# A change to a kernel

A Trainium2 kernel in raw Bass. Each change is traced through the code before it is run; then its result is given, and at the end why.

## The inputs

From the reference program:

~~~python
D_MODEL = 1024
BATCH = 1
SEQ = 256
DEPTH = 2
PLE_DIM = 256
ROPE_THETA = 10000.0
EPS = 1e-6
NEG_INF = -1e30
HEAD_DIM = 64
A_HEADS = 8
A_KV_GROUPS = 2
A_CMP_LEN = 32
A_CMP_STRIDE = 16
A_CMP_HIDDEN = 256
A_SEL_LEN = 64
A_TOPK = 16
A_WINDOW = 512
A_Q_CHUNK = 128
A_FORCE_BONUS = 1e4
B_HEADS = 8
B_KV_HEADS = 2
B_WINDOW = 128
B_BLOCK = 128
C_HEADS = 8
C_Q_RANK = 256
C_KV_RANK = 256
C_NOPE = 64
C_ROPE = 32
C_V = 64
C_Q_BLOCK = 128
D_FF = int(math.ceil(8 * D_MODEL / 3 / 256)) * 256
A_Q = A_HEADS * HEAD_DIM
A_KV = A_KV_GROUPS * HEAD_DIM
A_GATES = A_HEADS * 3
B_Q = B_HEADS * HEAD_DIM
B_KV = B_KV_HEADS * HEAD_DIM
IN_SIZES = (A_Q, A_KV, A_KV, A_KV, A_KV, A_KV, A_KV, A_GATES, B_Q, B_KV, B_KV, C_Q_RANK, C_KV_RANK, C_ROPE)
IN_COLS = sum(IN_SIZES)
A_OUT = A_HEADS * HEAD_DIM
B_OUT = B_HEADS * HEAD_DIM
C_OUT = C_HEADS * C_V
MEM_LEN = 256
CONV_WIDTH = 4
SSD_D_INNER = D_MODEL
SSD_HEAD_DIM = 64
SSD_HEADS = SSD_D_INNER // SSD_HEAD_DIM
SSD_GROUPS = 2
def setup_inputs(seed=0):
    out = dict(first_inputs(seed))
    for name, value in second_inputs(seed + 1).items():
        if name != "x":
            out[name + "_2"] = value
    return out
def setup_inputs(seed=0):
    import zlib
    import numpy as np
    out = dict(_drawn_inputs(seed))
    spreads = {}
    factors = {'a_cmp_pos_k': 5.27,
     'b_sinks': 5.005,
     'c_q_norm': 5.286,
     'c_kv_norm': 3.265,
     'ple_norm': 3.438,
     'norm_xattn_2': 8.0,
     'norm_mem_2': 8.0,
     'norm_ffn_2': 7.651,
     'norm_final_2': 8.698,
     'ssd_conv_b_2': 3.256,
     'ssd_norm_2': 4.419,
     'ml_conv_b_2': 4.407,
     'ml_i_bias_2': 64.0,
     'ml_norm_2': 7.428,
     'hgrn_lb_logits_2': 8.0,
     'hgrn_norm_2': 6.205}
    for name, (base, spread) in spreads.items():
        noise = np.random.default_rng([zlib.crc32(name.encode()), seed]).standard_normal(out[name].shape)
        drawn = base * np.exp(spread * noise) if base else spread * noise
        out[name] = __import__('jax').numpy.asarray(drawn.astype(out[name].dtype))
    for name, factor in factors.items():
        out[name] = (out[name] * factor).astype(out[name].dtype)
    return out
~~~

## The kernel

This version passes the check below. Parts that the changes do not touch are left out, as marked.

~~~python
from contextlib import ExitStack, contextmanager
import numpy as np
import concourse.bass as bass
from concourse import mybir
F32 = mybir.dt.float32
F32R = mybir.dt.float32r
I32 = mybir.dt.int32
U32 = mybir.dt.uint32
ALU = mybir.AluOpType
ACT = mybir.ActivationFunctionType
AX = mybir.AxisListType.X
P = 128
D = 1024
KT = D // P
T = 256
MT = T // P
# ... lines 17 to 19 left out
HD = 64
BLK = 512
CHUNK_BLOCKS = 4
CHUNK = BLK * CHUNK_BLOCKS
ARENA = 28600
SLOTS = 8
N_CMP = (T - 32) // 16 + 1
D_FF = 2816
FF_T = D_FF // P
# ... lines 29 to 35 left out
GROUPS = MT * SLOTS_PER_TOKEN // PER_GROUP
# ... lines 37 to 40 left out
    at, out = 0, {}
# ... lines 42 to 63 left out
CHUNKS_1 = sum(chunks_of(k, n) for _, k, n in STREAM_1)
# ... lines 65 to 67 left out
def bc(ap, shape):
    return ap.to_broadcast(list(shape))
class Chain:
    def __init__(self, eng, sem):
        self.eng, self.sem, self.n = eng, sem, 0
# ... lines 73 to 81 left out
    def __init__(self, k, n, chunk0, group0):
        self.k, self.n, self.chunk0, self.group0 = k, n, chunk0, group0
# ... lines 84 to 87 left out
    def __init__(self, k, ph, start, without=0):
        self.k, self.ph = k, ph
        self.first, self.last = ph.first_chunk, k.next_chunk - without
        self.done = {"high": self.first, "low": self.first}
        self.high, self.end = k.at_parts(start, self.HIGH_SLOTS, CHUNK)
# ... lines 93 to 103 left out
        whole = k.ring[:, v % SLOTS, :]
        dve.tensor_tensor(k.ring_low[v % SLOTS], whole, self.high[:, c % self.HIGH_SLOTS, :].bitcast(F32), ALU.subtract
                          ).then_inc(self.ph.sem("chunk_split"), 1)
    def first_high(self, act, count):
        for v in range(self.done["high"], self.first + count):
            self.chunk_high(act, v)
        self.done["high"] = max(self.done["high"], self.first + count)
    def first_low(self, dve, count):
        for v in range(self.done["low"], self.first + count):
            self.chunk_low(dve, v)
        self.done["low"] = max(self.done["low"], self.first + count)
    def high_for(self, act, lin, n, ahead=2):
        for v in self.upto("high", lin, n, ahead):
            self.chunk_high(act, v)
    def low_for(self, dve, lin, n, ahead=2):
        for v in self.upto("low", lin, n, ahead):
            self.chunk_low(dve, v)
    def upto(self, part, lin, n, ahead):
        end = min(lin.chunk0 + -(-(n + 1) * lin.k // CHUNK_BLOCKS) + ahead, self.last)
        begin, self.done[part] = self.done[part], max(end, self.done[part])
        return range(begin, end)
    def parts(self, v, block):
        cols = slice(block % CHUNK_BLOCKS * BLK, (block % CHUNK_BLOCKS + 1) * BLK)
        return (self.high[:, (v - self.first) % self.HIGH_SLOTS, cols], self.k.ring_low[v % SLOTS][:, cols])
class Operand:
    def __init__(self, ph, name, whole, high, low):
        self.whole, self.parts = whole, (high, low)
        self.high_ready, self.split_ready = ph.sem(name + "_high"), ph.sem(name + "_split")
    def make_high(self, act):
        act.activation(self.parts[0], self.whole, ACT.Copy).then_inc(self.high_ready, 1)
    def make_low(self, dve):
        dve.wait_ge(self.high_ready, 1)
        dve.tensor_tensor(self.parts[1], self.whole, self.parts[0].bitcast(F32), ALU.subtract).then_inc(self.split_ready, 1)
    def wait(self, pe):
        pe.wait_ge(self.split_ready, 1)
        return self.parts
class Phase:
    def __init__(self, kern, name, stack):
        self.kern, self.name, self.stack, self.sems = kern, name, stack, {}
        self.first_chunk, self.groups = kern.next_chunk, 0
    def sem(self, what):
        if what not in self.sems:
            self.sems[what] = self.kern.nc.alloc_semaphore(name=f"{self.name}_{what}_{self.kern.n_phases}")
        return self.sems[what]
    def linear(self, name, grouped=True):
# ... lines 149 to 151 left out
        lin = Linear(kt, n, k.next_chunk, self.groups)
# ... lines 153 to 157 left out
class Kernel:
    def __init__(self, nc, dram, stack):
        self.nc, self.dram, self.stack = nc, dram, stack
        self.n_phases = self.n_parts = 0
        self.stream, self.stream_at, self.next_chunk = STREAM_1, 0, 0
        self.layer = None
        self.cleared = []
        def sb(name, shape, dt=F32):
            return stack.enter_context(nc.sbuf_tensor(name, shape, dt))
# ... lines 167 to 172 left out
        self.par = sb("par", [P, PAR_W])
        self.gain_row = sb("gain_row", [P, D])
        self.ident = sb("ident", [P, P])
        self.ones = sb("ones", [P, P])
# ... lines 177 to 184 left out
        self.stat = sb("stat", [P, 8, 64])
# ... lines 186 to 189 left out
        self.hT_low = self.parts("hT_low", hT_offset, KT, T)[:]
        self.ps = stack.enter_context(nc.psum_tensor("ps", [P, 8, BLK], F32))
# ... lines 192 to 196 left out
    def at_parts(self, start, *shape):
        self.n_parts += 1
        end = start + int(np.prod(shape))
        assert end <= ARENA, (start, shape)
        return self.parts(f"parts{self.n_parts}", self.arena_offset + 4 * start, *shape)[:], end
# ... lines 202 to 210 left out
    def p1(self, name, n=None):
        a, w = P1[name]
        v = self.par[:, a:a + w]
        return v if n is None else v.rearrange("p (a b) -> p a b", a=n)
# ... lines 215 to 219 left out
    def phase(self, name):
        with ExitStack() as stack:
            ph = Phase(self, name, stack)
            yield ph
        self.n_phases += 1
    @contextmanager
    def engines(self, ph):
# ... lines 227 to 234 left out
    def uses_before(self, v):
        s = v % SLOTS
        if self.layer is not None:
            return self.layer * USES_1[s] + v // SLOTS
        return (DEPTH * USES_1[s] if self.stream is STREAM_2 else 0) + v // SLOTS
# ... lines 240 to 247 stand in the diff
                if a < CHUNKS_1:
                    source, uses = self.layer * CHUNKS_1 + a, self.uses_before(a)
                elif a >= VIRTUAL_1:
                    source, uses = (self.layer + 1) * CHUNKS_1 + (a - VIRTUAL_1), (self.layer + 1) * USES_1[s]
                else:
                    continue
            elif a < CHUNKS_2:
                source, uses = DEPTH * CHUNKS_1 + a, self.uses_before(a)
            else:
                continue
# ... lines 258 to 281 stand in the diff
            v = lin.chunk0 + block // CHUNK_BLOCKS
            if split:
                if block % CHUNK_BLOCKS == 0:
                    pe.wait_ge(ph.sem("chunk_split"), v - split.first + 1)
                high, low = split.parts(v, block)
# ... lines 287 to 306 left out
        last.then_inc(ph.sem("pair_done"), 1)
    def linear_piece(self, pe, ph, lin, xT, split, n, ks, fs, turned, done):
        g = lin.group0 + n
        pair = g % 2
        if g >= 2 and ks[0] == 0 and fs[0] == 0:
            pe.wait_ge(ph.sem(f"pair_free{pair}"), g // 2)
        frees = fs[-1] == 3
        for k in ks:
            if turned is not None:
                pe.wait_ge(turned.split_ready, k + 1)
            block = n * lin.k + k
            v = lin.chunk0 + block // CHUNK_BLOCKS
            pe.wait_ge(ph.sem("chunk_split"), v - split.first + 1)
            high, low = split.parts(v, block)
# ... lines 321 to 328 left out
            last.then_inc(ph.sem("pair_done" if done else "half_done"), 1)
    def take(self, eng, ph, lin, n, release=True):
        g = lin.group0 + n
        eng.wait_ge(ph.sem("pair_done"), g + 1)
        block = n * lin.k + lin.k - 1
        if release and lin.chunk_ends(block):
            eng.sem_inc(self.ring_free[(lin.chunk0 + block // CHUNK_BLOCKS) % SLOTS], 1)
        pair = g % 2
        return self.ps[:, 2 * pair:2 * pair + 2, :], ph.sem(f"pair_free{pair}")
    def keep_busy(self, pe, bank, count):
        for _ in range(count):
            pe.matmul(self.ps[:, bank, 0:2 * P], self.ident[:], self.causal[:], start=True, stop=True)
# ... lines 341 to 348 left out
    def turned(self, eng, ph, name, i, banks):
        eng.wait_ge(ph.sem(f"{name}_turned"), i + 1)
        return self.ps[:, banks[i % len(banks)], :]
    def root_table(self, act):
        act.activation(self.unit[:, 1:2], self.unit[:, 0:1], ACT.Sqrt)
    def rstd_vector_before(self, dve, ph, link, ss, ms, width, tag=""):
        ins = dve.tensor_scalar(ms, ss, 1.0 / width, EPS, ALU.mult, ALU.add)
        ins.then_inc(ph.sem("mean_ready" + tag), 1)
    def rstd_scalar(self, act, ph, link, ms, y, tag="", turn=1):
        act.wait_ge(ph.sem("mean_ready" + tag), turn)
        act.activation(y, ms, ACT.Sqrt).then_inc(ph.sem("rough_ready" + tag), 1)
    def rstd_vector_after(self, dve, ph, link, ms, y, t, tag="", turn=1):
# ... lines 361 to 366 left out
class Turned:
    def __init__(self, ph, sources, parts, diag=None, tag="mix_"):
        self.kern, self.sources, self.high, self.low, self.diag = ph.kern, sources, parts[0], parts[1], diag
        self.groups = len(sources) * KT // 2
        self.turned, self.high_ready, self.split_ready = (ph.sem(tag + what) for what in ("turned", "high_ready", "split_ready"))
        self.diag_ready = ph.sem(tag + "diag_ready") if diag is not None else None
    def bank(self, i):
        return self.kern.ps[:, 4 + i // 2 % 4, (i % 2) * T:(i % 2 + 1) * T]
    def turn(self, pe):
# ... lines 376 to 379 left out
        for j in range(self.groups):
            if j >= 4:
                pe.wait_ge(self.split_ready, 2 * (j - 4) + 2)
# ... lines 383 to 390 left out
            last.then_inc(self.turned, 1)
    def make_high(self, act):
        for i in range(2 * self.groups):
            act.wait_ge(self.turned, i // 2 + 1)
            gain = self.sources[i // KT][1]
            act.activation(self.high[:, i, :], self.bank(i), ACT.Copy, scale=gain[:, i % KT:i % KT + 1]).then_inc(self.high_ready, 1)
    def make_low(self, dve):
        for i in range(2 * self.groups):
            dve.wait_ge(self.high_ready, 2 * (i // 2) + 2)
            gain = self.sources[i // KT][1]
            dve.scalar_tensor_tensor(out=self.low[:, i, :], in0=self.bank(i), scalar=gain[:, i % KT:i % KT + 1],
                                     in1=self.high[:, i, :].bitcast(F32), op0=ALU.mult, op1=ALU.subtract).then_inc(self.split_ready, 1)
class Norm(Turned):
    def __init__(self, ph, x, gain, parts, diag, junk=None, tag="norm_", stat=0):
        super().__init__(ph, [(x, gain)], parts, diag[:, 0:MT * P].rearrange("p (m t) -> p m t", m=MT), tag)
        self.ph, self.x, self.tag = ph, x, tag
        flat = lambda a: self.kern.ps[:, a:a + 2, :].rearrange("p a b -> p (a b)")
        self.junk = junk or (flat(0), flat(2))
        self.ss, self.ms, self.y, self.t = (self.kern.stat[:, i, stat:stat + MT] for i in range(4))
        self.squares_summed = ph.sem(tag + "squares_summed")
    def squares(self, act):
        act.activation(self.junk[0], self.x[:, 0, :], ACT.Square, accum_out=self.ss[:, 0:1]).then_inc(self.squares_summed, 1)
        self.kern.rstd_scalar(act, self.ph, None, self.ms, self.y, self.tag)
    def statistics(self, dve, link):
        link(dve.tensor_tensor_reduce(self.junk[1], self.x[:, 1, :], self.x[:, 1, :], 1.0, 0.0, ALU.mult, ALU.add, self.ss[:, 1:2]))
        dve.wait_ge(self.squares_summed, 1)
        self.kern.rstd_vector_before(dve, self.ph, link, self.ss, self.ms, D, self.tag)
# ... lines 418 to 423 stand in the diff
        junk, _ = k.at(0, 2, D)
        with k.engines(ph) as block:
            @block.scalar
            def _(act):
                act.activation(junk[:, 0, :], k.x[:, 0, :], ACT.Square, accum_out=ss[:, 0:1]).then_inc(ph.sem("squares_summed"), 1)
                k.rstd_scalar(act, ph, None, ms, y)
            @block.vector
            def _(dve):
                link = Chain(dve, ph.sem("dve_chain"))
                link(dve.tensor_tensor_reduce(junk[:, 1, :], k.x[:, 1, :], k.x[:, 1, :], 1.0, 0.0, ALU.mult, ALU.add, ss[:, 1:2]))
                dve.wait_ge(ph.sem("squares_summed"), 1)
# ... lines 435 to 439 left out
def constants_phase(k):
    with k.phase("constants") as ph:
# ... lines 442 to 451 left out
        with k.engines(ph) as block:
            @block.sync
            def _(sp):
                sp.dma_start(posi, k.dram["positions"]).then_inc(ph.sem("positions_loaded"), 16)
                sp.dma_start(freq, k.dram["freq"]).then_inc(ph.sem("freq_loaded"), 16)
                sp.dma_start(k.x[:], k.dram["x"]).then_inc(ph.sem("x_loaded"), 16)
                sp.dma_start(k.par[:], k.dram["params"][0]).then_inc(ph.sem("par_loaded"), 16)
                for s in range(SLOTS):
                    sp.dma_start(k.ring[:, s, :], k.dram["stream"][s]).then_inc(k.ring_full[s], 16)
                sp.wait_ge(ph.sem("x_loaded"), 16)
                sp.wait_ge(ph.sem("par_loaded"), 16)
# ... lines 463 to 486 left out
                link = Chain(dve, ph.sem("dve_chain"))
# ... lines 488 to 506 left out
            def _(act):
                act.wait_ge(ph.sem("angles_ready"), 1)
                act.activation(k.rope[:, 0], red, ACT.Sin)
                act.activation(k.rope[:, 1], ang, ACT.Sin)
                act.wait_ge(ph.sem("unit_set"), 1)
                k.root_table(act)
def rotate(dve, link, x, out, cos, sin, t1, t2):
    _, mt, heads, width = x.shape
    half = width // 2
# ... lines 516 to 524 left out
class Tiles1:
    def __init__(self, k):
        a = 0
        self.gT, a = k.at(a, 24, T)
# ... lines 529 to 535 left out
        self.sgate, a = k.at(a, MT, 24)
        self.x_high, b = k.at_parts(a, KT, T)
        self.x_low, b = k.at_parts(b, KT, T)
        self.kcmpT, a = k.at(a, N_CMP)
        self.vcmp, a = k.at(a, 2, HD)
# ... lines 541 to 547 stand in the diff
        self.t1, a = k.at(a, MT, 8, 32)
        self.t2, a = k.at(a, MT, 8, 32)
        self.project_end = a
        self.qcT, a = k.at(shared, 8, T)
        self.kcT, a = k.at(a, 8, T)
# ... lines 553 to 568 left out
        self.merged_low, _ = k.at_parts(shared, KT, T)
        self.mergedT, a = k.at(shared, KT, T)
        self.tmp, a = k.at(a, 4, T)
        self.branch_end = a
        self.merged_high, _ = k.at_parts(0, KT, T)
        self.heads_high, b = k.at_parts(24 * T, 3, 4, T)
        assert b <= shared - 3 * 4 * T
def project_phase(k, z):
    with k.phase("project") as ph:
        lins = [ph.linear(n) for n in ("rot0", "rot1", "rot2", "values", "latents")]
        gates = ph.linear("gates")
# ... lines 580 to 582 left out
        parts = (z.x_high, z.x_low)
        split = Split(k, ph, z.project_end)
        norm = Norm(ph, k.x, k.p1("mix_norm"), parts, z.rot[:, 0].rearrange("p j h d -> p (j h d)"))
        with k.engines(ph) as block:
            @block.sync
            def _(sp):
                k.load_ahead(sp, ph)
                if k.layer == 0:
                    sp.dma_start(k.gain_row[:], k.dram["gain_rows"][0]).then_inc(ph.sem("gain_loaded"), 16)
                    sp.wait_ge(ph.sem("gain_loaded"), 16)
# ... lines 593 to 612 left out
            def _(dve):
                link = Chain(dve, ph.sem("dve_chain"))
# ... lines 615 to 636 left out
                for i in range(7):
                    bank = k.turned(dve, ph, "heads", i, [6, 7])
# ... lines 639 to 671 left out
        ss, ms, y, t = (k.stat[:, i, 0:4] for i in range(4))
# ... lines 673 to 679 left out
            def _(sp):
                k.load_ahead(sp, ph)
            @block.gpsimd
            def _(pool):
                pool.memset(z.win[0:HD, :, 2 * N_CMP:n4], 0.0).then_inc(ph.sem("windows_padded"), 1)
                pool.memset(z.win[HD:P, :, 0:2 * N_CMP], 0.0).then_inc(ph.sem("windows_padded"), 1)
# ... lines 686 to 692 left out
                act.sem_inc(ph.sem("squares_summed"), 1)
# ... lines 694 to 714 left out
                link = Chain(dve, ph.sem("dve_chain"))
# ... lines 716 to 724 left out
                dve.wait_ge(ph.sem("squares_summed"), 1)
# ... lines 726 to 741 left out
                dve.tensor_copy(z.hidT.rearrange("p j a n -> p (j a n)"), k.ps[:, 7, 0:2 * n4]).then_inc(ph.sem("hidden_ready"), 1)
# ... lines 743 to 789 left out
                pe.wait_ge(ph.sem("hidden_ready"), 1)
# ... lines 791 to 807 left out
    def __init__(self, q, key, value, n_keys, scale, out, mask=None, coef=None, sink=None, add=False,
                 contract=1, pieces=1, mixed=False):
        self.q, self.key, self.value, self.n_keys, self.scale, self.out = q, key, value, n_keys, scale, out
        self.mask, self.coef, self.sink, self.add = mask, coef, sink, add
# ... lines 812 to 818 left out
def attention_phase(k, name, batches, probs, probsT, sums, nmax, out_banks):
    nb = len(batches)
    with k.phase(name) as ph:
# ... lines 822 to 825 left out
        with k.engines(ph) as block:
# ... lines 827 to 869 left out
            def _(dve):
                link = Chain(dve, ph.sem("dve_chain"))
# ... lines 872 to 904 left out
                def scale(b):
# ... lines 906 to 936 left out
            def _(act):
                link = Chain(act, ph.sem("act_chain"))
# ... lines 939 to 948 left out
                def copy(b):
# ... lines 950 to 954 left out
                    tiles = len(bt.key_tiles)
                    act.activation(probsT[0:n, b % 2, 0:tiles].rearrange("p a h q -> p a (h q)"), k.ps[0:n, 4:4 + tiles, :],
                                   ACT.Copy).then_inc(ph.sem("probs_turned_copied"), 1)
                exps(0)
                exps(1)
                for b in range(nb):
# ... lines 961 to 1129 stand in the diff
                    dve.sem_inc(free, 1)
                    x_part = k.x[:, :, n * BLK:(n + 1) * BLK]
                    link(dve.tensor_tensor(x_part, x_part, part, ALU.add))
def first_layer(k):
    k.next_chunk, k.stream_at = 0, 0
# ... lines 1135 to 1138 left out
    gate = z.sgate.rearrange("p m (c h) -> p m c h", c=3)
    sinks = k.p1("sinks")
    group = lambda h: slice(HD * (h // 2), HD * (h // 2) + HD)
    for pair in range(2):
        for m in range(MT):
# ... lines 1144 to 1156 left out
            batches += [
                Batch(q_a, lambda h, c: z.kcmpT[group(h), :], lambda h, kt, j: z.vcmp[0:N_CMP, h // 2, :], N_CMP,
                      HD ** -0.5, outs[0], k.cmp_mask[:, m], both(gate[:, m, 0]), mixed=True),
                Batch(q_a, keys(0), vals(1), n_keys, HD ** -0.5, outs[0], causal, both(gate[:, m, 1]), add=True, mixed=True),
                Batch(q_a, keys(1), vals(2), n_keys, HD ** -0.5, outs[0], causal, both(gate[:, m, 2]), add=True, mixed=True),
                Batch(q_b, keys(2), vals(3), n_keys, HD ** -0.5, outs[1], band, sink=both(sinks), mixed=True),
                Batch(q_c, lambda h, c, n=n_keys, head=head: z.kcT[0:96, head(h), 0:n],
# ... lines 1164 to 1173 stand in the diff
        a = 0
        self.xcT, a = k.at(a, 20, T)
        self.xmT, a = k.at(a, KT, T + 3)
        self.z, a = k.at(a, MT, D)
        self.og, a = k.at(a, MT, D)
        self.small, a = k.at(a, MT, 24)
        h_high, _ = k.at_parts(a, KT, T)
        self.h_parts = (h_high, k.hT_low)
        self.yb, a = k.at(a, MT, D)
        self.ya, a = k.at(a, MT, D)
        self.shared = a
# ... lines 1185 to 1196 left out
        self.tmp, a = k.at(a, MT, 16)
        self.split = a
def even_mixer_phase(k, z):
    with k.phase("even_mixer") as ph:
# ... lines 1201 to 1216 left out
        ss, ms, y, t = (k.stat[:, i, 8:12] for i in range(4))
        parts = z.h_parts
        split = Split(k, ph, z.split)
        norm = Norm(ph, k.x, k.p2("norm_mix"), parts, z.og[:, 0, :])
        with k.engines(ph) as block:
            @block.sync
            def _(sp):
                k.load_ahead(sp, ph)
# ... lines 1225 to 1293 left out
            def _(pool):
                pool.memset(z.xbcT[:, :, 0:3], 0.0).then_inc(ph.sem("padded"), 1)
                pool.memset(z.xmT[:, :, 0:3], 0.0).then_inc(ph.sem("padded"), 1)
# ... lines 1297 to 1328 left out
                    act.sem_inc(ph.sem("squares_summed"), 1)
# ... lines 1330 to 1379 left out
                link = Chain(dve, ph.sem("dve_chain"))
# ... lines 1381 to 1475 left out
                dve.wait_ge(ph.sem("squares_summed"), 2)
# ... lines 1477 to 1480 left out
def mlstm_phase(k, z):
    with k.phase("mlstm") as ph:
        H, DH = 4, 256
# ... lines 1484 to 1496 left out
        tmp, mintra, bend, rmax, m_prev, wt, den, bmt = (st(8 + i) for i in range(8))
        tmp2 = tmp.rearrange("p (m h) -> p m h", m=MT)
        ss, ms, y, t = (st(16 + i) for i in range(4))
# ... lines 1500 to 1504 left out
            def _(sp):
                k.load_ahead(sp, ph)
# ... lines 1507 to 1541 left out
                act.sem_inc(ph.sem("squares_summed"), 1)
                k.rstd_scalar(act, ph, link, ms, y)
            @block.gpsimd
            def _(pool):
                pool.memset(v[:, :, :, DH:DH + 1], 1.0).then_inc(ph.sem("ones_column"), 1)
            @block.vector
            def _(dve):
                link = Chain(dve, ph.sem("dve_chain"))
# ... lines 1550 to 1619 left out
                dve.wait_ge(ph.sem("squares_summed"), 1)
# ... lines 1621 to 1704 left out
        lin = ph.linear(lin_name)
        mix_low, _ = k.at_parts(at, KT * len(sources), T)
        mix_high, a = k.at_parts(spare, KT * len(sources), T)
        split = Split(k, ph, a)
# ... lines 1709 to 1711 left out
            def _(sp):
                k.load_ahead(sp, ph)
            @block.tensor
            def _(pe):
                mix.turn(pe)
                k.linear_tok(pe, ph, lin, (mix_high, mix_low), split=split, turned=mix)
            @block.scalar
            def _(act):
                split.first_high(act, 1)
                mix.make_high(act)
                split.high_for(act, lin, 1)
                k.root_table(act)
            @block.vector
            def _(dve):
                split.first_low(dve, 1)
                mix.make_low(dve)
                add_to_x(k, dve, ph, lin, split)
# ... lines 1729 to 1732 left out
        self.h_parts = (h_high, k.hT_low)
        self.v, a = k.at(a, MT, D)
        self.gate, a = k.at(a, MT, D)
        self.kT, a = k.at(a, KT, T)
        self.qT, a = k.at(a, KT, T)
        self.kd, _ = k.at(a, MT, 8, P)
        self.fT, a = k.at(a, KT, T)
        self.state, _ = k.at(a, 3, 8, P)
# ... lines 1741 to 1750 left out
        self.split = a
# ... lines 1752 to 1756 left out
        parts = z.h_parts
        split = Split(k, ph, z.split)
        norm = Norm(ph, k.x, k.p2("norm_mix"), parts, z.gate[:, 0, :])
# ... lines 1760 to 1773 left out
            def _(sp):
                k.load_ahead(sp, ph)
# ... lines 1776 to 1820 left out
            def _(pool):
                link = Chain(pool, ph.sem("pool_chain"))
                link(pool.memset(z.reset, 1.0))
                link(pool.memset(z.reset.rearrange("p (c l) -> p c l", l=HD)[:, :, 0:1], 0.0))
                pool.sem_inc(ph.sem("reset_ready"), 1)
# ... lines 1826 to 2009 left out
            def _(sp):
                sp.dma_start(memory, k.dram["mem"]).then_inc(ph.sem("mem_loaded"), 16)
                k.load_ahead(sp, ph)
# ... lines 2013 to 2544 left out
                def _(sp):
                    sp.dma_start(dram["out"], k.x[:]).then_inc(ph.sem("stored"), 16)
                    sp.wait_ge(ph.sem("stored"), 16)
# ... lines 2548 to 2642 left out
~~~

## The check

Each version is built for the chip and then run in the instruction-level simulator with its race detector on. The run must end, and the outputs must be finite and agree with the reference within bounds. A version can fail by a data race, a semaphore race, a deadlock, NaN or inf, wrong values, a read of memory that it has not written, or a refusal by the build. The simulator fills memory that was never written with NaN and refuses most reads of bytes that still belong to an earlier tile.

## Change 1, to the kernel above

~~~diff
--- before.py
+++ after.py
@@ -240,8 +240,9 @@
     def wait_chunk(self, eng, v):
         uses = self.uses_before(v)
         eng.wait_ge(self.ring_full[v % SLOTS], uses * 16 + 16)
-    def load_ahead(self, sp, ph):
-        for v in range(ph.first_chunk, self.next_chunk):
+    def load_ahead(self, sp, ph, first=None, end=None):
+        end = self.next_chunk if end is None else end
+        for v in range(ph.first_chunk if first is None else first, end):
             a = v + SLOTS
             s = a % SLOTS
             if self.layer is not None:
@@ -258,24 +259,26 @@
             sp.wait_ge(self.ring_free[s], uses)
             sp.dma_start(self.ring[:, s, :], self.dram["stream"][source]
                          ).then_inc(self.ring_full[s], 16)
-        if self.layer is not None and self.next_chunk == CHUNKS_1:
+        if self.layer is not None and end == CHUNKS_1:
             for a in range(max(CHUNKS_1 + SLOTS, VIRTUAL_1), VIRTUAL_1 + SLOTS):
                 s = a % SLOTS
                 sp.wait_ge(self.ring_free[s], (self.layer + 1) * USES_1[s])
                 sp.dma_start(self.ring[:, s, :], self.dram["stream"][(self.layer + 1) * CHUNKS_1 + (a - VIRTUAL_1)]
                              ).then_inc(self.ring_full[s], 16)
-    def linear_tok(self, pe, ph, lin, xT, widths=None, split=None, turned=None):
+    def linear_tok(self, pe, ph, lin, xT, widths=None, split=None, turned=None, between={}):
         for n in range(lin.n):
-            self.linear_group(pe, ph, lin, xT, False, widths, split, n, turned)
-    def linear_T(self, pe, ph, lin, xT, split=None, turned=None):
+            self.linear_group(pe, ph, lin, xT, False, widths, split, n, turned, between)
+    def linear_T(self, pe, ph, lin, xT, split=None, turned=None, between={}):
         for n in range(lin.n):
-            self.linear_group(pe, ph, lin, xT, True, None, split, n, turned)
-    def linear_group(self, pe, ph, lin, xT, feature_major, widths, split, n, turned=None):
+            self.linear_group(pe, ph, lin, xT, True, None, split, n, turned, between)
+    def linear_group(self, pe, ph, lin, xT, feature_major, widths, split, n, turned=None, between={}):
         g = lin.group0 + n
         pair = g % 2
         if g >= 2:
             pe.wait_ge(ph.sem(f"pair_free{pair}"), g // 2)
         for k in range(lin.k):
+            if (n, k) in between:
+                between[n, k](pe)
             if turned is not None and n == 0:
                 pe.wait_ge(turned.split_ready, k + 1)
             block = n * lin.k + k
@@ -418,6 +421,43 @@
         self.kern.rstd_vector_after(dve, self.ph, link, self.ms, self.y, self.t, self.tag)
         for m in range(MT):
             dve.tensor_scalar(self.diag[:, m, :], self.kern.ident[:], self.y[:, m:m + 1], None, ALU.mult).then_inc(self.diag_ready, 1)
+class LateNorm:
+    HALF = KT // 2
+    def __init__(self, ph, x, gain, parts, junk, tag, stat=0):
+        self.ph, self.kern, self.x, self.gain, self.high, self.low, self.junk, self.tag = ph, ph.kern, x, gain, parts[0], parts[1], junk, tag
+        self.ss, self.ms, self.y, self.t = (self.kern.stat[:, i, stat:stat + MT] for i in range(4))
+        self.x_added, self.turned, self.high_ready, self.split_ready, self.squares_summed, self.root_ready = (
+            ph.sem(tag + what) for what in ("x_added", "turned", "high_ready", "split_ready", "squares_summed", "root_ready"))
+    def bank(self, i):
+        return self.kern.ps[:, 4 + i // 2, (i % 2) * T:(i % 2 + 1) * T]
+    def tiles(self, half):
+        return range(self.HALF * half, self.HALF * half + self.HALF)
+    def turn(self, pe, half):
+        pe.wait_ge(self.x_added, half + 1)
+        for i in self.tiles(half):
+            for m in range(MT):
+                last = pe.transpose(self.bank(i)[:, m * P:(m + 1) * P], self.x[:, m, i * P:(i + 1) * P], self.kern.ident[:])
+            if i % 2 == 1:
+                last.then_inc(self.turned, 1)
+    def make_high(self, act, half):
+        for i in self.tiles(half):
+            act.wait_ge(self.turned, i // 2 + 1)
+            act.activation(self.high[:, i, :], self.bank(i), ACT.Copy, scale=self.gain[:, i:i + 1]).then_inc(self.high_ready, 1)
+    def make_low(self, dve, half):
+        for i in self.tiles(half):
+            dve.wait_ge(self.high_ready, 2 * (i // 2) + 2)
+            dve.scalar_tensor_tensor(out=self.low[:, i, :], in0=self.bank(i), scalar=self.gain[:, i:i + 1],
+                                     in1=self.high[:, i, :].bitcast(F32), op0=ALU.mult, op1=ALU.subtract).then_inc(self.split_ready, 1)
+    def squares(self, act):
+        act.wait_ge(self.x_added, 2)
+        act.activation(self.junk[0], self.x[:, 0, :], ACT.Square, accum_out=self.ss[:, 0:1]).then_inc(self.squares_summed, 1)
+        self.kern.rstd_scalar(act, self.ph, None, self.ms, self.y, self.tag)
+    def statistics(self, dve, link):
+        link(dve.tensor_tensor_reduce(self.junk[1], self.x[:, 1, :], self.x[:, 1, :], 1.0, 0.0, ALU.mult, ALU.add, self.ss[:, 1:2]))
+        dve.wait_ge(self.squares_summed, 1)
+        self.kern.rstd_vector_before(dve, self.ph, link, self.ss, self.ms, D, self.tag)
+        self.kern.rstd_vector_after(dve, self.ph, link, self.ms, self.y, self.t, self.tag)
+        dve.sem_inc(self.root_ready, 1)
 def last_norm_phase(k, name):
     with k.phase(name) as ph:
         ss, ms, y, t = (k.stat[:, i, 0:MT] for i in range(4))
@@ -541,7 +581,7 @@
         self.vC, a = k.at(a, MT, 8, HD)
         self.oT_low, _ = k.at_parts(a, 3, 4, T)
         self.oT, a = k.at(a, 3, 4, T)
-        shared = a
+        shared = self.shared = a
         assert b <= shared
         self.rot, a = k.at(shared, MT, 3, 8, HD)
         self.kvc, a = k.at(a, MT, 2, P)
@@ -961,169 +1001,205 @@
                     copy(b)
                     if b + 2 < nb:
                         exps(b + 2)
-def branches_phase(k, z):
-    with k.phase("branches") as ph:
-        lins = [ph.linear(f"branch_{c}") for c in "abc"]
-        w_out = ph.linear("w_out")
-        heads = Operand(ph, "heads", z.oT, z.heads_high, z.oT_low)
-        merged = Operand(ph, "merged", z.mergedT, z.merged_high, z.merged_low)
-        split = Split(k, ph, z.branch_end)
-        with k.engines(ph) as block:
-            @block.sync
-            def _(sp):
-                k.load_ahead(sp, ph)
-            @block.tensor
-            def _(pe):
-                k.keep_busy(pe, 7, 12)
-                parts = heads.wait(pe)
-                for i, lin in enumerate(lins):
-                    k.linear_T(pe, ph, lin, [part[:, i] for part in parts], split)
-                k.linear_tok(pe, ph, w_out, merged.wait(pe), split=split)
-            @block.scalar
-            def _(act):
-                heads.make_high(act)
-                split.high_for(act, lins[2], 1)
-                act.wait_ge(ph.sem("merged_ready"), 1)
-                merged.make_high(act)
-                split.high_for(act, w_out, 1)
-                k.root_table(act)
-            @block.vector
-            def _(dve):
-                link = Chain(dve, ph.sem("dve_chain"))
-                heads.make_low(dve)
-                for i, lin in enumerate(lins):
-                    for n in range(2):
-                        split.low_for(dve, lin, n)
-                        pair, free = k.take(dve, ph, lin, n)
-                        x = pair.rearrange("p a (b t) -> p (a b) t", b=2)
-                        gate = z.gT[:, KT * i + 4 * n:KT * i + 4 * n + 4, :]
-                        part = z.mergedT[:, 4 * n:4 * n + 4, :]
-                        to = part if i == 0 else z.tmp
-                        dve.tensor_tensor(to, x, gate, ALU.mult).then_inc(free, 1)
-                        dve.wait_ge(free, (lin.group0 + n + 2) // 2)
-                        if i > 0:
-                            link(dve.tensor_tensor(part, part, z.tmp, ALU.add))
-                dve.sem_inc(ph.sem("merged_ready"), 1)
-                merged.make_low(dve)
-                add_to_x(k, dve, ph, w_out, split)
 def add_to_x(k, dve, ph, lin, split):
     for n in range(lin.n):
         split.low_for(dve, lin, n)
         pair, free = k.take(dve, ph, lin, n)
         x = k.x[:, :, n * BLK:(n + 1) * BLK]
         dve.tensor_tensor(x, pair, x, ALU.add).then_inc(free, 1)
-def ffn_phase(k, h_parts):
-    with k.phase("ffn") as ph:
-        lin, down = ph.linear("ffn_in"), ph.linear("ffn_down")
-        hidden_high, a = k.at_parts(KT * T, FF_T, T)
+def back_phase(k, z):
+    with k.phase("back") as ph:
+        lins = [ph.linear(f"branch_{c}") for c in "abc"]
+        w_out, ffn_in, down, gate, proj = (ph.linear(n) for n in ("w_out", "ffn_in", "ffn_down", "ple_gate", "ple_proj"))
+        high, a = k.at_parts(KT * T, KT, T)
+        g, _ = k.at(a, MT, D)
+        hidden_high, a = k.at_parts(a, FF_T, T)
         hidden_low, a = k.at_parts(a, FF_T, T)
+        assert a <= z.shared
+        p_low, _ = k.at_parts(z.shared, 2, T)
+        pT, a = k.at(z.shared, 2, T)
+        p_high, a = k.at_parts(a, 2, T)
+        assert a <= z.branch_end
+        split = Split(k, ph, z.branch_end)
+        scaled, a = k.at(split.end, 2, T)
+        silu, a = k.at(a, 2, 2, T)
         whole, a = k.at(a, 2, 2, T)
-        sig, a = k.at(a, 2, 2, T)
-        split = Split(k, ph, a)
-        norm = Norm(ph, k.x, k.p1("ffn_norm"), h_parts, whole.rearrange("p a b t -> p (a b t)"))
+        root_row, a = k.at(a, T)
+        diag = scaled.rearrange("p a t -> p (a t)")[:, 0:MT * P].rearrange("p (m t) -> p m t", m=MT)
+        junk = (silu.rearrange("p a b t -> p (a b t)"), whole.rearrange("p a b t -> p (a b t)"))
+        p = Operand(ph, "p", pT, p_high, p_low)
+        parts = (high, k.hT_low)
+        norm = LateNorm(ph, k.x, k.p1("ffn_norm"), parts, junk, "ffn_")
+        gate_norm = LateNorm(ph, k.x, k.p1("ple_norm"), parts, junk, "ple_", stat=8)
+        by_row = lambda ap: bc(ap.unsqueeze(1), [P, 2, T])
+        half = KT // 2
         with k.engines(ph) as block:
             @block.sync
             def _(sp):
-                k.load_ahead(sp, ph)
+                k.load_ahead(sp, ph, end=ffn_in.chunk0)
+                sp.wait_ge(ph.sem("merged_split"), 2)
+                sp.wait_ge(ph.sem("pair_done"), w_out.group0 + 2)
+                sp.dma_start(pT, k.dram["pT"][k.layer]
+                             ).then_inc(ph.sem("p_loaded"), 16)
+                k.load_ahead(sp, ph, ffn_in.chunk0, gate.chunk0)
+                sp.wait_ge(gate_norm.split_ready, KT)
+                sp.dma_start(k.par[:], k.dram["params"][k.layer + 1]
+                             ).then_inc(ph.sem("par_loaded"), 16)
+                k.load_ahead(sp, ph, gate.chunk0)
+                sp.wait_ge(ph.sem("par_loaded"), 16)
             @block.tensor
             def _(pe):
-                norm.turn(pe)
-                k.linear_T(pe, ph, lin, h_parts, split, turned=norm)
-                pe.wait_ge(ph.sem("hidden_low"), lin.n)
-                k.linear_tok(pe, ph, down, (hidden_high, hidden_low), split=split)
+                def rows_of_root(pe):
+                    pe.wait_ge(norm.split_ready, KT)
+                    pe.wait_ge(ph.sem("diag_ready"), MT)
+                    for m in range(MT):
+                        last = pe.matmul(k.ps[:, 4, m * P:(m + 1) * P], k.ones[:], diag[:, m, :], start=True, stop=True)
+                    last.then_inc(ph.sem("root_spread"), 1)
+                k.keep_busy(pe, 7, 8)
+                for i, lin in enumerate(lins):
+                    pe.wait_ge(ph.sem("heads_split"), i + 1)
+                    k.linear_T(pe, ph, lin, (z.heads_high[:, i], z.oT_low[:, i]), split)
+                k.linear_tok(pe, ph, w_out, (z.merged_high, z.merged_low), split=split, between={
+                    (0, 0): lambda pe: pe.wait_ge(ph.sem("merged_split"), 1),
+                    (0, half): lambda pe: pe.wait_ge(ph.sem("merged_split"), 2),
+                    (1, 5): lambda pe: norm.turn(pe, 0)})
+                k.linear_T(pe, ph, ffn_in, parts, split, turned=norm, between={
+                    (0, half - 1): lambda pe: norm.turn(pe, 1),
+                    (1, 0): rows_of_root})
+                pe.wait_ge(ph.sem("hidden_low"), ffn_in.n)
+                k.linear_tok(pe, ph, down, (hidden_high, hidden_low), split=split, between={
+                    (1, FF_T - 5): lambda pe: gate_norm.turn(pe, 0)})
+                k.linear_tok(pe, ph, gate, parts, split=split, turned=gate_norm, between={
+                    (0, half - 1): lambda pe: gate_norm.turn(pe, 1)})
+                k.linear_tok(pe, ph, proj, p.wait(pe), split=split)
             @block.scalar
             def _(act):
+                def merged_high(n):
+                    act.wait_ge(ph.sem("merged_ready"), n + 1)
+                    cols = slice(half * n, half * n + half)
+                    act.activation(z.merged_high[:, cols, :], z.mergedT[:, cols, :], ACT.Copy).then_inc(ph.sem("merged_high"), 1)
                 def round_hidden(n):
                     act.wait_ge(ph.sem("hidden_ready"), n + 1)
                     act.activation(hidden_high[:, 2 * n:2 * n + 2, :], whole[:, n % 2], ACT.Copy).then_inc(ph.sem("hidden_high"), 1)
+                split.first_high(act, 1)
+                for i in range(3):
+                    act.activation(z.heads_high[:, i], z.oT[:, i], ACT.Copy).then_inc(ph.sem("heads_high"), 1)
+                split.high_for(act, lins[2], 0, 1)
+                k.root_table(act)
+                merged_high(0)
+                split.high_for(act, lins[2], 1, 1)
+                merged_high(1)
+                split.high_for(act, w_out, 1, 0)
+                norm.make_high(act, 0)
+                split.high_for(act, w_out, 1, 2)
+                norm.make_high(act, 1)
                 norm.squares(act)
-                split.first_high(act, 1)
-                norm.make_high(act)
-                for n in range(lin.n):
-                    split.high_for(act, lin, n)
+                for n in range(ffn_in.n):
+                    split.high_for(act, ffn_in, n)
                     if n >= 1:
                         round_hidden(n - 1)
-                    pair, _ = k.take(act, ph, lin, n)
-                    if n >= 2:
-                        act.wait_ge(ph.sem("hidden_ready"), n - 1)
-                    act.activation(sig[:, n % 2].rearrange("p a t -> p (a t)"), pair[:, 0, :], ACT.Silu
-                                   ).then_inc(ph.sem("gate_done"), 1)
-                round_hidden(lin.n - 1)
-                split.high_for(act, down, 1)
+                    act.wait_ge(ph.sem("gate_scaled"), n + 1)
+                    act.activation(silu[:, n % 2], scaled, ACT.Silu).then_inc(ph.sem("gate_done"), 1)
+                round_hidden(ffn_in.n - 1)
+                k.root_table(act)
+                act.wait_ge(ph.sem("p_loaded"), 16)
+                p.make_high(act)
+                split.high_for(act, down, 1, 0)
+                gate_norm.make_high(act, 0)
+                split.high_for(act, down, 1, 2)
+                gate_norm.make_high(act, 1)
+                gate_norm.squares(act)
+                act.wait_ge(gate_norm.root_ready, 1)
+                for n in range(2):
+                    split.high_for(act, gate, n)
+                    pair, free = k.take(act, ph, gate, n)
+                    for m in range(MT):
+                        last = act.activation(g[:, m, n * BLK:(n + 1) * BLK], pair[:, m, :], ACT.Sigmoid, scale=gate_norm.y[:, m:m + 1])
+                        if m < MT - 1:
+                            last.then_inc(ph.sem("gate_half"), 1)
+                    last.then_inc(free, 1)
                 k.root_table(act)
             @block.vector
             def _(dve):
                 link = Chain(dve, ph.sem("dve_chain"))
+                def heads_low(i):
+                    dve.wait_ge(ph.sem("heads_high"), i + 1)
+                    dve.tensor_tensor(z.oT_low[:, i], z.oT[:, i], z.heads_high[:, i].bitcast(F32), ALU.subtract
+                                      ).then_inc(ph.sem("heads_split"), 1)
+                def merged_low(n):
+                    dve.wait_ge(ph.sem("merged_high"), n + 1)
+                    cols = slice(half * n, half * n + half)
+                    dve.tensor_tensor(z.merged_low[:, cols, :], z.mergedT[:, cols, :], z.merged_high[:, cols, :].bitcast(F32), ALU.subtract
+                                      ).then_inc(ph.sem("merged_split"), 1)
                 def low_of_hidden(n):
                     dve.wait_ge(ph.sem("hidden_high"), n + 1)
                     high = hidden_high[:, 2 * n:2 * n + 2, :]
                     dve.tensor_tensor(hidden_low[:, 2 * n:2 * n + 2, :], whole[:, n % 2], high.bitcast(F32), ALU.subtract
                                       ).then_inc(ph.sem("hidden_low"), 1)
+                def add_block(lin, n, done):
+                    pair, free = k.take(dve, ph, lin, n)
+                    x = k.x[:, :, n * BLK:(n + 1) * BLK]
+                    dve.tensor_tensor(x, pair, x, ALU.add).then_inc(free, 1)
+                    dve.wait_ge(free, (lin.group0 + n + 2) // 2)
+                    dve.sem_inc(done, 1)
+                split.first_low(dve, 1)
+                for i in range(3):
+                    heads_low(i)
+                for i, lin in enumerate(lins):
+                    for n in range(2):
+                        split.low_for(dve, lin, n, 2 if (i, n) < (2, 0) else 1)
+                        pair, free = k.take(dve, ph, lin, n)
+                        x = pair.rearrange("p a (b t) -> p (a b) t", b=2)
+                        gates = z.gT[:, KT * i + 4 * n:KT * i + 4 * n + 4, :]
+                        part = z.mergedT[:, 4 * n:4 * n + 4, :]
+                        to = part if i == 0 else z.tmp
+                        dve.tensor_tensor(to, x, gates, ALU.mult).then_inc(free, 1)
+                        dve.wait_ge(free, (lin.group0 + n + 2) // 2)
+                        if i > 0:
+                            link(dve.tensor_tensor(part, part, z.tmp, ALU.add))
+                        if i == 2:
+                            dve.sem_inc(ph.sem("merged_ready"), 1)
+                            merged_low(n)
+                split.low_for(dve, w_out, 1, 0)
+                add_block(w_out, 0, norm.x_added)
+                norm.make_low(dve, 0)
+                split.low_for(dve, w_out, 1, 1)
+                add_block(w_out, 1, norm.x_added)
+                split.low_for(dve, w_out, 1, 2)
+                norm.make_low(dve, 1)
                 norm.statistics(dve, link)
-                split.first_low(dve, 1)
-                norm.make_low(dve)
-                for n in range(lin.n):
-                    split.low_for(dve, lin, n)
+                for m in range(MT):
+                    dve.tensor_scalar(diag[:, m, :], k.ident[:], norm.y[:, m:m + 1], None, ALU.mult).then_inc(ph.sem("diag_ready"), 1)
+                split.low_for(dve, ffn_in, 0)
+                dve.wait_ge(ph.sem("root_spread"), 1)
+                link(dve.tensor_copy(root_row, k.ps[:, 4, 0:T]))
+                for n in range(ffn_in.n):
+                    split.low_for(dve, ffn_in, n)
                     if n >= 1:
                         low_of_hidden(n - 1)
-                    pair, free = k.take(dve, ph, lin, n, release=False)
-                    up = pair[:, 1, :].rearrange("p (a t) -> p a t", a=2)
+                    pair, free = k.take(dve, ph, ffn_in, n)
+                    if n >= 1:
+                        dve.wait_ge(ph.sem("gate_done"), n)
+                    dve.tensor_tensor(scaled, pair[:, 0, :].rearrange("p (a t) -> p a t", a=2), by_row(root_row), ALU.mult
+                                      ).then_inc(ph.sem("gate_scaled"), 1)
+                    up = whole[:, n % 2]
+                    dve.tensor_tensor(up, pair[:, 1, :].rearrange("p (a t) -> p a t", a=2), by_row(root_row), ALU.mult).then_inc(free, 1)
+                    dve.wait_ge(free, (ffn_in.group0 + n + 2) // 2)
                     dve.wait_ge(ph.sem("gate_done"), n + 1)
-                    if n >= 2:
-                        dve.wait_ge(ph.sem("hidden_low"), n - 1)
-                    dve.tensor_tensor(whole[:, n % 2], up, sig[:, n % 2], ALU.mult).then_inc(ph.sem("hidden_ready"), 1)
-                    dve.wait_ge(ph.sem("hidden_ready"), n + 1)
-                    dve.sem_inc(free, 1)
-                low_of_hidden(lin.n - 1)
-                add_to_x(k, dve, ph, down, split)
-def ple_phase(k, h_parts):
-    with k.phase("ple") as ph:
-        gate, proj = ph.linear("ple_gate"), ph.linear("ple_proj")
-        g, a = k.at(KT * T, MT, D)
-        p_low, _ = k.at_parts(a, 2, T)
-        pT, a = k.at(a, 2, T)
-        p_high, a = k.at_parts(a, 2, T)
-        p = Operand(ph, "p", pT, p_high, p_low)
-        split = Split(k, ph, a)
-        norm = Norm(ph, k.x, k.p1("ple_norm"), h_parts, g[:, 0, :])
-        with k.engines(ph) as block:
-            @block.sync
-            def _(sp):
-                sp.dma_start(pT, k.dram["pT"][k.layer]
-                             ).then_inc(ph.sem("p_loaded"), 16)
-                sp.wait_ge(norm.split_ready, KT)
-                sp.dma_start(k.par[:], k.dram["params"][k.layer + 1]
-                             ).then_inc(ph.sem("par_loaded"), 16)
-                k.load_ahead(sp, ph)
-                sp.wait_ge(ph.sem("par_loaded"), 16)
-            @block.tensor
-            def _(pe):
-                norm.turn(pe)
-                k.linear_tok(pe, ph, gate, h_parts, split=split, turned=norm)
-                k.linear_tok(pe, ph, proj, p.wait(pe), split=split)
-            @block.scalar
-            def _(act):
-                norm.squares(act)
-                split.first_high(act, 1)
-                norm.make_high(act)
+                    dve.tensor_tensor(up, up, silu[:, n % 2], ALU.mult).then_inc(ph.sem("hidden_ready"), 1)
+                low_of_hidden(ffn_in.n - 1)
+                p.make_low(dve)
+                split.low_for(dve, down, 1, 0)
+                add_block(down, 0, gate_norm.x_added)
+                gate_norm.make_low(dve, 0)
+                split.low_for(dve, down, 1, 1)
+                add_block(down, 1, gate_norm.x_added)
+                split.low_for(dve, down, 1, 2)
+                gate_norm.make_low(dve, 1)
+                gate_norm.statistics(dve, link)
+                split.low_for(dve, gate, 1)
                 for n in range(2):
-                    split.high_for(act, gate, n)
-                    if n == 0:
-                        act.wait_ge(ph.sem("p_loaded"), 16)
-                        p.make_high(act)
-                    pair, free = k.take(act, ph, gate, n)
-                    act.activation(g[:, :, n * BLK:(n + 1) * BLK], pair, ACT.Sigmoid).then_inc(free, 1)
-                k.root_table(act)
-            @block.vector
-            def _(dve):
-                link = Chain(dve, ph.sem("dve_chain"))
-                norm.statistics(dve, link)
-                split.first_low(dve, 1)
-                norm.make_low(dve)
-                split.low_for(dve, gate, 1)
-                p.make_low(dve)
-                for n in range(2):
-                    dve.wait_ge(ph.sem(f"pair_free{n}"), 1)
+                    dve.wait_ge(ph.sem("pair_free%d" % ((gate.group0 + n) % 2)), (gate.group0 + n) // 2 + 1)
                     pair, free = k.take(dve, ph, proj, n)
                     part = g[:, :, n * BLK:(n + 1) * BLK]
                     link(dve.tensor_tensor(part, pair, part, ALU.mult))
@@ -1164,10 +1240,7 @@
                       lambda h, kt, j, head=head: z.vC[:, kt, head(h), :], n_keys, 96 ** -0.5, outs[2], causal, mixed=True),
             ]
     attention_phase(k, "attention", batches, z.probs, z.probsT, z.sum, z.nmax, [k.ps[:, 6:7, :], k.ps[:, 7:8, :]])
-    branches_phase(k, z)
-    h_parts = (k.at_parts(0, KT, T)[0], k.hT_low)
-    ffn_phase(k, h_parts)
-    ple_phase(k, h_parts)
+    back_phase(k, z)
     assert k.stream_at == len(STREAM_1) and k.next_chunk == CHUNKS_1
 class TilesEven:
     def __init__(self, k):
~~~

### Trace

1. Hunks in order.
- `load_ahead` gains `first` and `end`; the tail tests `end == CHUNKS_1`.
- `linear_group` gains `between`, called at (n, k) after the `pair_free` wait and before the `split_ready` and chunk waits.
- `LateNorm`: banks 4 to 7, unnormalised transposes in halves, statistics later; new semaphores per tag.
- `shared` becomes an attribute.
- Branches, ffn and ple become one `back_phase`: arena overlays, pT and par DMAs, `root_row`, `scaled`, `silu`, `whole`, group numbers 0 to 24.
- `first_layer` calls only that phase.

2. Numbering. Branches use groups 0-5 and 6 chunks (k=4, n=2 each); w_out groups 6-7, 4 chunks; ffn_in groups 8-18, 22 chunks; down 19-20, 11 chunks; gate 21-22, 4 chunks; proj 23-24, 1 chunk. PE waits `g // 2`: g=8 needs 4 increments of `pair_free0`, from 0, 2, 4, 6. For g=21, `pair_free1` needs 10, from groups 1 to 19. DVE's own wait `(group0+n+2)//2` gives 4 for g=7, 10 for g=19 and 11 for g=20, each counting its own increment. These are exact.

3. SP order. The first call covers relative v 0..9 and loads up to ffn chunk 7. Then `merged_split` 2 and `pair_done` 8 are awaited; neither needs a later load. The second call ends at v = gate.chunk0-1 and requests up to gate chunk 7, so all five remaining chunks are in the ring before `gate_norm.split_ready` is awaited. The tail runs only in the third call, where `end` is `next_chunk`. A next-layer load in the loop waits for all uses of its slot; its last user is v itself. No cycle.

4. Branch start. Could DVE's `low_for(b, 1, 2)` want chunks ACT does not round? Its end is b+2+2 = c+2; ACT's `high_for(lins[2], 0, 1)` ends at c+1+1 = c+2. Equal. For c, n=1 both end at w_out+1, ACT after `merged_high(0)`, which needs `merged_ready` 1, given by DVE after c group 0. DVE's `merged_low(0)` waits for that. PE's (0,4) wait for `merged_split` 2 needs c group 1 only, already issued.

5. merged bytes. `merged_high` is at 0..2048 words, over gT[0:8], branch a's gates, last read before. c reads gT[16:24] at 4096..6144. `merged_low` half 0 overlays mergedT[0:4] while ACT reads mergedT[4:8] for half 1: disjoint. `sem_inc(merged_ready)` follows `link(...)`, whose body is not printed; its use as a chained completion wait is consistent throughout.

6. w_out insertion at (1,5), block 13. PE waits `x_added` 1. DVE first does `low_for(w_out,1,0)`: chunk 3, whose high slot depends on chunk 3-HIGH_SLOTS. HIGH_SLOTS and the slot wait are left out; with three or more slots that chunk is already consumed. The old `add_to_x` also lowered all four chunks before group 0 was taken. Then `add_block` 0 posts x columns 0:512, exactly the tiles 0-3 that the turn reads. Its sem_inc follows a wait on `free`, so the add has completed.

7. ffn_in (0,3): `turn(1)` waits `x_added` 2. DVE needs `make_low(0)`, then ffn chunk 0 low, for which ACT's `high_for(w_out,1,2)` follows `make_high(0)`. PE has needed only chunk 0 and `split_ready` 1..3. Turned counts reach 2, then 4, against waits i//2+1 = 1,1,2,2,3,3,4,4. Closed.

8. Bank collisions. Halves use banks 4,5 and 6,7; pairs use 0-3. DVE waits `2*(i//2)+2`, so ACT is finished with both tiles of a bank before DVE reads. `rows_of_root` writes bank 4 after `norm.split_ready` 8, so both readers are done. Diag lies in `scaled`; DVE overwrites it only after `root_spread`. The ones-matmul puts y[token] on every partition in row form, right for feature-major output.

9. ffn loop. n=0: scaled, then `up`, free wait 5, `gate_done` 1, multiply. n=1: `low_of_hidden(0)` waits `hidden_high` 1, then `gate_done` 1 before scaled is rewritten. n=10: free wait (8+10+2)//2 = 10. The old `hidden_low` wait before rewriting `whole` is gone. Can `whole[:,0]` at n=2 be overwritten while `low_of_hidden(0)` reads it? That read is issued in n=1 before `up`, and DVE then waits for `up`'s increment; the Trainium skill's PSUM page calls the VectorE queue strict FIFO. ACT's read of it is covered by `hidden_high` 1. silu[0] at n=2 is protected by `hidden_ready` 2 in `round_hidden(1)`. Only DVE reads the pair banks now, so releasing through `up` covers `scaled` too.

10. Junk. ACT's Square writes silu, DVE's writes `whole`. For ple, `hidden_ready` 11 and `hidden_high` 11 precede. The removed branches/ffn/ple boundaries ordered pT against mergedT: now `pair_done` 8 and `merged_split` 2 cover PE, ACT and DVE. pT takes 512 words at shared, p_high the next 512, inside mergedT.

11. down at (1,17), block 39: `x_added` 1 needs all eleven chunks lowered. Chunk 10 reuses the high slot of chunk 7 (three slots) or 8 (two), blocks 28-31 or 32-35, all issued. Chunk 10's ring slot comes from chunk 2. No dependence on `take(down,0)`, since block 21 ends no chunk. gate (0,3) mirrors step 7.

12. Overlays. high 2048..4096 replaces gT[8:16]. hidden_high 4096..9728 covers gT[16:24] and heads_high 6144..9216, both dead by then. hidden_low ends at 15360 with an assert against `shared`. g at 4096..6144 is written after `pair_done` 22, behind PE's down reads. The value of `shared` and the split size are in left-out lines, so neither that assert nor ARENA 28600 can be totalled.

13. gate. ACT waits `root_ready`, then Sigmoid with per-partition scale y; pair[:, m] is token tile m, so the factor is right. m=0 increments an unused `gate_half`; m=1 frees. DVE waits `pair_free1` 11 and `pair_free0` 12, counts that include ACT's. DVE's earlier increments are ordered by PE's waits 10 and 11. The par DMA follows `split_ready` 8, after the last gain reads. y uses stat columns 8:10, apart from 0:2.

14. Values: the rstd factor commutes with both linears and is applied to gate and up before Silu, and to gate before Sigmoid. F32 throughout, but for the high and low parts, which are F32R.

15. Nothing printed fails. The riskiest new access is PE reading k.x by halves, closed by the `free` wait before `sem_inc(done)`; the remaining risk is the unseen space total and high-slot wait. The forecast is a pass.

Verdict before the run: it passes the check (chance of passing: 83 in 100).

### Result

The version passed the check.

## Why change 1 passed

A near version deadlocked:

~~~text
DeadlockException: Deadlock detected!
simulate(): machine quiescent with 52 timeline(s) still parked — deadlock:
  core 0 I-2869: parked on SemWait { wait: SyncWait { sync_type: semaphore, id: 130, ant_name: Some("ring_free6"), wait_mode: sem_ge_imm, wait_value: Some(8), wait_reg: None }, receive_overhead_ns: 0 }
  core 0 I-4489: parked on SemWait { wait: SyncWait { sync_type: semaphore, id: 218, ant_name: Some("back_chunk_split_4"), wait_mode: sem_ge_imm, wait_value: Some(35), wait_reg: None }, receive_overhead_ns: 29 }
~~~

From that version to this one:

~~~diff
--- before.py
+++ after.py
@@ -1037,9 +1037,10 @@
             @block.sync
             def _(sp):
-                k.load_ahead(sp, ph, end=gate.chunk0)
+                k.load_ahead(sp, ph, end=ffn_in.chunk0)
                 sp.wait_ge(ph.sem("merged_split"), 2)
-                sp.wait_ge(ph.sem("pair_done"), ffn_in.group0 + 1)
+                sp.wait_ge(ph.sem("pair_done"), w_out.group0 + 2)
                 sp.dma_start(pT, k.dram["pT"][k.layer]
                              ).then_inc(ph.sem("p_loaded"), 16)
+                k.load_ahead(sp, ph, ffn_in.chunk0, gate.chunk0)
                 sp.wait_ge(gate_norm.split_ready, KT)
                 sp.dma_start(k.par[:], k.dram["params"][k.layer + 1]
~~~

The place that could most easily have deadlocked is where ACT waits `act.wait_ge(ph.sem("p_loaded"), 16)` before `split.high_for(act, down, 1, 0)`. So SP must issue the `pT` transfer without waiting for any use of a `down` chunk past the first two, which the `ffn_in` calls have already split.

In the near version SP first ran `k.load_ahead(sp, ph, end=gate.chunk0)`. Each turn that reloads a slot first waits on `ring_free` of the slot of chunk v, and the last of these turns need `down` chunks consumed.

Counted from the phase start, the branches have 6 chunks, `w_out` 4 and `ffn_in` 22, so `down` is 32 to 42. The last `ffn_in` calls split only through chunk 33. I-4489, likely on the tensor queue, waits for `back_chunk_split_4` at 35, which is chunk 34. I-2869, likely SP, waits for `ring_free6` at 8. The circle is: SP waits for a free slot, PE for chunk 34, DVE's low part for ACT's high part, ACT for `p_loaded`, and SP has not reached that transfer.

Here the first call ends at `ffn_in.chunk0`. It waits only for chunks through 9. The `pT` transfer follows `pair_done` 8, and the second `load_ahead` comes after it. The rule comes from the code's wait order and the message. The order also keeps `pT` off bytes still read: `merged_split` 2 and `pair_done` 8 cover `mergedT` and `merged_low`.

The trace in hindsight. The forecast was right. Step 3 decided it by showing that the waits before the `pT` transfer need no later load, but it closed with "No cycle" and never followed ACT's `p_loaded` wait, the edge on which the near version hung. Step 3 is false where it says call two "requests up to gate chunk 7": `gate` has four chunks, and the last load for this phase is the single `proj` chunk, 47 from the phase start. Steps 5, 6 and 12 rested on left-out lines: the body of `link`, the high-slot wait and count, and the space totals. The pass settles these for the simulator and the build; a run on the chip was not run.

To carry over. When phases are merged and one queue issues both ring reloads and an operand's transfer, list every engine that waits for that transfer. Check that no reload placed before it needs chunks which that engine prepares only after its wait.
